# A change to a kernel

A Trainium2 kernel in raw Bass. Each change is traced through the code before it is run; then its result is given, and at the end why.

## The inputs

From the reference program:

~~~python
D_MODEL = 1024
BATCH = 1
SEQ = 1024
DEPTH = 1
N_MIXERS = 2
N_HGRN_LAYERS = (DEPTH + N_MIXERS - 1) // N_MIXERS
N_ATTN_LAYERS = (DEPTH - 1 + N_MIXERS - 1) // N_MIXERS
HGRN_HEAD_DIM = 128
HGRN_HEADS = D_MODEL // HGRN_HEAD_DIM
HGRN_CHUNK = 64
ATTN_HEADS = 16
ATTN_HEAD_DIM = D_MODEL // ATTN_HEADS
DILATED_GROUPS = ((128, 1), (512, 4), (2048, 16))
N_GROUPS = len(DILATED_GROUPS)
ATTN_BLOCK = 128
MLP_HIDDEN = 4 * D_MODEL
NORM_EPS = 1e-6
MIX_WIDTH = D_MODEL
CONV_WIDTH = MIX_WIDTH // 2
CONV_GROUPS = 8
CONV_K = 3
RET_WIDTH = MIX_WIDTH - CONV_WIDTH
RET_HEADS = 4
RET_HEAD_DIM = RET_WIDTH // RET_HEADS
RET_CHUNK = 128
ROPE_BASE = 10000.0
D_FF = 4 * D_MODEL
IN_COLS = 3 * CONV_WIDTH + 4 * RET_WIDTH
_drawn_inputs = setup_inputs
def setup_inputs(seed=0):
    out = dict(first_inputs(seed))
    for name, value in second_inputs(seed + 1).items():
        if name != "x":
            out[name + "_2"] = value
    return out
def setup_inputs(seed=0):
    import zlib
    import numpy as np
    out = dict(_drawn_inputs(seed))
    spreads = {}
    factors = {'hgrn_out_norm': 3.254, 'ret_norm_g_2': 3.215, 'norm_mlp': 2.721, 'conv_norm_g_2': 2.883}
    for name, (base, spread) in spreads.items():
        noise = np.random.default_rng([zlib.crc32(name.encode()), seed]).standard_normal(out[name].shape)
        drawn = base * np.exp(spread * noise) if base else spread * noise
        out[name] = __import__('jax').numpy.asarray(drawn.astype(out[name].dtype))
    for name, factor in factors.items():
        out[name] = (out[name] * factor).astype(out[name].dtype)
    return out
~~~

## The kernel

This version passes the check below. Parts that the changes do not touch are left out, as marked.

~~~python
from contextlib import ExitStack
import numpy as np
import concourse.bass as bass
from concourse import mybir
ALU = mybir.AluOpType
ACT = mybir.ActivationFunctionType
F32 = mybir.dt.float32
F32R = mybir.dt.float32r
U8 = mybir.dt.uint8
P = 128
D = 1024
S = 1024
KT = D // P
HALF = 512
NH = S // HALF
# ... lines 16 to 21 left out
WINO_GROUPS = 6
PAIRS = KT // 2
# ... lines 24 to 28 left out
MLP_PLAIN_UP = WINO + (WINO + PAIRS) * WINO_GROUPS - 2
MLP_PLAIN_DOWN = MLP_PLAIN_UP + KT - 2
MLP_UNITS = MLP_PLAIN_DOWN + KT
B11, T1, B21, B22, T3, T2, T4 = range(7)
A11, A12, S1, S2, S3, S4, A22 = range(7)
PAIR_PRODUCTS = 6 * PAIRS
# ... lines 35 to 44 left out
HG_ORDER = ("v", "L7", "L0", "k", "L1", "kv", "L2", "T", "L3", "o", "L4", "L5", "L6", "back")
# ... lines 46 to 49 left out
T_HGRN = T_NORM0 + 2
# ... lines 51 to 60 left out
def hgrn_step(n, name):
    order = HG_ORDER
    if isinstance(n, int):
        order = {1: HG_NEWER, HEADS1 + 1: HG_OLDER}.get(n, HG_ORDER)
        first = T_HGRN if n == 1 else T_HGRN2 + len(HG_ORDER) * (n - 2)
        return first + order.index(name)
# ... lines 67 to 78 left out
def step_number(step):
    if isinstance(step, int):
        return step
    n, stride, first = step
    return n * stride + first
def step_pair(step):
    return (step if isinstance(step, int) else step[2]) % 2
def earlier_uses(step, back=0):
    if isinstance(step, int):
        return (step + back) // 2
    n, stride, first = step
    return n * (stride // 2) + (first + back) // 2
def build(nc, stream, x_t, gains, conv_w, lower_bound, head_rows, head_scalars, rope, ident_in, ones_in, masks_in, out_t):
    with ExitStack() as ctx:
# ... lines 93 to 103 left out
        def sem(name):
            return ctx.enter_context(nc.semaphore(name))
        KB = 1024
        at_x, at_r0, at_r1 = room(32 * KB), room(64 * KB), room(64 * KB)
        x_res = place("x_res", [P, KT, S], at=at_x)
# ... lines 109 to 111 left out
        w_raw = place("w_raw", [P, 2, KT, P])
        w_hi = place("w_hi", [P, 2, KT, P], F32R)
        at_w_lo = room(8 * KB)
        w_lo = place("w_lo", [P, 2, KT, P], F32R, at=at_w_lo)
# ... lines 116 to 118 left out
        sq_sum = place("sq_sum", [P, NH, HALF], at=at_sum)
        g_in = place("g_in", [P, NH, HALF], at=at_sum)
# ... lines 121 to 127 left out
        sig = place("sig", [P, NH, HALF], at=at_sig)
        sq_sum_g = place("sq_sum_g", [P, NH, HALF], at=at_inv)
# ... lines 130 to 154 left out
        op_hi = [place(f"wino{n}_hi", [P, 2, HALF], F32R, at=at_r1 + n * 8 * KB) for n in range(7)]
        op_lo = [place(f"wino{n}_lo", [P, 2, HALF], F32R, at=at_r1 + n * 8 * KB + 4 * KB) for n in range(7)]
        op_raw = [place(f"wino{n}", [P, 2, HALF], at=at_r1 + n * 8 * KB + 4 * KB) for n in range(7)]
        a = at_r1 + 56 * KB
        more_hi = [place(f"w_more_hi{slot}", [P, 6, P], F32R, at=a + slot * 3 * KB) for slot in range(2)]
        at_s34 = (at_sig, a + 6 * KB)
        s34_lo = [place(f"w_s34_lo{slot}", [P, 4, P], F32R, at=at_s34[slot]) for slot in range(2)]
        s12 = [place(f"w_s12_{slot}", [P, 4, P], at=at_w_lo + (slot * KT + 4) * P * 4) for slot in range(2)]
        s34 = [place(f"w_s34_{slot}", [P, 4, P], at=at_s34[slot]) for slot in range(2)]
# ... lines 164 to 181 left out
        side_ps = ctx.enter_context(nc.psum_tensor("side_ps", [P, 2, S], F32))
        w_landed = [sem("w_landed0"), sem("w_landed1")]
        first_landed = [[sem(f"unit{u}_landed{part}") for part in range(3)] + [w_landed[u]] for u in range(2)]
# ... lines 185 to 188 left out
        high_begun = sem("high_begun")
        high_made = sem("high_made")
        w_split = sem("w_split")
        tiles_used = sem("tiles_used")
        prod = sem("prod")
        evac = sem("evac")
        side_done = sem("side_done")
        side_taken = [sem("side_taken_even"), sem("side_taken_odd")]
        gains_in = sem("gains_in")
        params_in = sem("params_in")
        tables_in = sem("tables_in")
        ret_consts_in = sem("ret_consts_in")
        x_landed = [[sem(f"x{half}_landed{k}") for k in range(KT)] for half in range(NH)]
# ... lines 202 to 207 stand in the diff
        t_made = sem("t_made")
        s_high = sem("s_high")
        s_ready = sem("s_ready")
        u_ready = sem("u_ready")
        u_high = sem("u_high")
        sq_ready = sem("sq_ready")
        norm_sum = sem("norm_sum")
        var_ready = sem("var_ready")
        root_ready = sem("root_ready")
        sq_added = sem("sq_added")
        h_high = sem("h_high")
        h_ready = sem("h_ready")
        q_sig, gates, g_sig = sem("q_sig"), sem("gates"), sem("g_sig")
# ... lines 221 to 236 left out
        bank_a = [side_ps[:, 0, 0:HALF], side_ps[:, 0, HALF:S]]
        bank_b = side_ps[:, 1, 0:HALF]
        bank_c = side_ps[:, 1, HALF:S]
# ... lines 240 to 243 left out
        LAST_ORDER = [(m, half) for m in range(KT - 2) for half in range(NH)]
        LAST_ORDER += [(m, half) for half in range(NH) for m in (KT - 2, KT - 1)]
        block = ctx.enter_context(nc.Block())
        @block.sync
        def _(sp):
            def load_unit(u, slot):
                sp.dma_start(w_raw[:, slot], stream[bass.ds(u, 1)].rearrange("u p k m -> (u p) k m")
                             ).then_inc(w_landed[slot], 16)
            def load_units(first, end):
                with sp.Fori(first // 2, end // 2) as i:
                    for slot in range(2):
                        sp.wait_ge(w_split, i * 2 + (slot - 1))
                        load_unit(i * 2 + slot, slot)
            def load_first(u, part):
                ks = slice(part * KT // 4, (part + 1) * KT // 4)
                sp.dma_start(w_raw[:, u, ks], stream[u, :, ks]).then_inc(first_landed[u][part], 16)
            def load_x(half, k):
                tok = slice(half * HALF, (half + 1) * HALF)
# ... lines 262 to 275 left out
            for k in range(KT):
                u = U_OUT1 + k
                sp.wait_ge(w_split, u - 1)
                load_unit(u, u % 2)
                sp.dma_start(x_res[:, k], x_t[k]).then_inc(x_again[k], 16)
            load_units(U_OUT1 + KT, UNITS)
            for half in range(NH):
                for k in range(KT):
                    tok = slice(half * HALF, (half + 1) * HALF)
                    sp.wait_ge(final_tile, half * KT + k + 1)
                    sp.dma_start(out_t[k, :, tok], x_res[:, k, tok]).then_inc(stored, 16)
            sp.wait_ge(stored, 16 * NH * KT)
        @block.gpsimd
        def _(pool):
            def split_unit(u, slot):
# ... lines 291 to 294 left out
                nc.gpsimd.tensor_copy(w_hi[:, slot], w_raw[:, slot]).then_inc(high_made, 1)
                pool.wait_ge(high_made, u + 1)
                for part in range(4):
                    ks = slice(part * KT // 4, (part + 1) * KT // 4)
                    low = nc.gpsimd.tensor_tensor(w_lo[:, slot, ks], w_raw[:, slot, ks],
                                                  w_hi[:, slot, ks].bitcast(F32), ALU.subtract)
                low.then_inc(w_split, 1)
            def split_after_late_start(u, slot, seen):
                pool.wait_ge(w_landed[slot], (u - slot) * 8 + 16)
                pool.wait_ge(tiles_used, seen)
                early, last = slice(0, KT - 1), slice(KT - 1, KT)
                nc.gpsimd.tensor_copy(w_hi[:, slot, early], w_raw[:, slot, early])
                pool.drain()
                nc.gpsimd.tensor_tensor(w_lo[:, slot, early], w_raw[:, slot, early],
                                        w_hi[:, slot, early].bitcast(F32), ALU.subtract)
                pool.wait_ge(prod, u * 2 - 2)
                nc.gpsimd.tensor_copy(w_hi[:, slot, last], w_raw[:, slot, last]).then_inc(high_made, 1)
                pool.drain()
                nc.gpsimd.tensor_tensor(w_lo[:, slot, last], w_raw[:, slot, last],
                                        w_hi[:, slot, last].bitcast(F32), ALU.subtract).then_inc(w_split, 1)
            def split_units(first, end):
                with pool.Fori(first // 2, end // 2) as i:
                    for slot in range(2):
                        split_unit(i * 2 + slot, slot)
            def split_pair(u, slot, q):
                pool.wait_ge(w_landed[slot], (u - slot) * 8 + 16)
                def low(dst, src, high, highs):
# ... lines 322 to 333 stand in the diff
                def pairs(u, q):
                    for p in range(PAIRS):
                        split_pair(u + p, p % 2, q + p)
                with pool.Fori(0, WINO_GROUPS - 1) as g:
                    for slot in range(2):
                        split_unit(g * 8 + (u0 + 4 + slot), slot)
                    pairs(g * 8 + (u0 + 6), g * PAIRS + first_group * PAIRS)
                    for slot in range(2):
                        split_unit(g * 8 + (u0 + 10 + slot), slot)
                for slot in range(2):
                    split_unit(u0 + MLP_PLAIN_UP - 6 + slot, slot)
                pairs(u0 + MLP_PLAIN_UP - 4, (first_group + WINO_GROUPS - 1) * PAIRS)
            for u in range(2):
                for part in range(4):
                    ks = slice(part * KT // 4, (part + 1) * KT // 4)
                    pool.wait_ge(first_landed[u][part], 16)
                    high = nc.gpsimd.tensor_copy(w_hi[:, u, ks], w_raw[:, u, ks])
                    if part < 3:
                        high.then_inc(first_high[u], 1)
                        pool.wait_ge(first_high[u], part + 1)
# ... lines 354 to 356 left out
                    low = nc.gpsimd.tensor_tensor(w_lo[:, u, ks], w_raw[:, u, ks], w_hi[:, u, ks].bitcast(F32),
                                                  ALU.subtract)
                    low.then_inc(first_split[u] if part < 3 else w_split, 1)
# ... lines 360 to 368 left out
            split_mlp(U_MLP2, WINO_GROUPS)
            split_units(U_MLP2 + MLP_PLAIN_UP, UNITS)
        @block.tensor
        def _(pe):
            def begin(u, slot, half):
                if half == 0:
                    pe.wait_ge(w_split, u + 1)
                if not (isinstance(u, int) and u < 2):
                    pe.wait_ge(evac, u * 2 + (half - 3))
            def tiles(slot, half, region, ks, count=None, into=None):
                into = prod_ps[:, 2 * slot + half] if into is None else into
                act = slice(half * HALF, (half + 1) * HALF)
                for k in ks:
                    if count is not None:
                        pe.wait_ge(*count(k, half))
                    w_h, w_l = w_hi[:, slot, k], w_lo[:, slot, k]
# ... lines 385 to 389 left out
            def product(u, slot, half, region, count=None, mid=None):
                begin(u, slot, half)
                tiles(slot, half, region, range(KT // 2), count)
                if mid is not None:
                    mid()
                tiles(slot, half, region, range(KT // 2, KT), count).then_inc(prod, 1)
            def by_tile_then_half(ready, before):
                return lambda k, half: (ready, before + (2 * k + half + 1))
# ... lines 398 to 407 left out
            def units(u0, pairs, region, first=0):
                with pe.Fori(first, pairs) as j:
                    for slot in range(2):
                        for half in range(NH):
                            product(j * 2 + (u0 + slot), slot, half, region)
# ... lines 413 to 427 left out
            def turn(pair, src, chunks=range(NB)):
                for c in chunks:
                    mm = nc.tensor.transpose(side_ps[:, pair, c * BLK:(c + 1) * BLK],
                                             src[:, c * BLK:(c + 1) * BLK], ident[:])
# ... lines 432 to 440 left out
            def sums(pair, squares, groups=slice(0, 1), chunks=range(NB), finished=True):
# ... lines 442 to 447 left out
            def spread(pair, which=0, wide=None, chunks=range(NB)):
                for c in chunks:
                    src = tok_rms[:, which, c, 0:1].to_broadcast([P, P]) if wide is None else wide[:, c]
                    mm = nc.tensor.transpose(side_ps[:, pair, c * BLK:(c + 1) * BLK], src, ident[:])
# ... lines 452 to 462 left out
            def stage_start(u, region, count, t_norm, sums_count, roots):
                product(u, 0, 0, region, count)
                norm_sums(t_norm, sums_count)
                product(u, 0, 1, region, count)
                norm_spread(t_norm + 1, roots)
                product(u + 1, 1, 0, region)
                product(u + 1, 1, 1, region)
            def hgrn_iteration(n, par, mid_start=False):
# ... lines 471 to 530 left out
                mids = [turn_v_and_last_level, turn_k, kv_then_second_level, lambda: newer_level(3), None,
# ... lines 532 to 534 left out
                for j, (uu, slot, half) in enumerate(slots):
                    if mid_start and j < 5:
                        continue
                    product(uu, slot, half, 0, mid=mids[j])
# ... lines 539 to 545 left out
            def tiles_as_split(u, count):
                for k in range(KT):
                    if k % 2 == 0 and k < 6:
                        pe.wait_ge(first_split[u], k // 2 + 1)
                    elif k == 6:
                        pe.wait_ge(w_split, u + 1)
# ... lines 552 to 557 left out
            pe.wait_ge(w_split, 3)
# ... lines 559 to 575 left out
            def weight(slot, which, kk):
                if which <= S2:
                    return w_hi[:, slot, 2 * which + kk], w_lo[:, slot, 2 * which + kk]
                if which == A22:
                    return more_hi[slot][:, 4 + kk], a22_lo[slot][:, kk]
                at = 2 * (which - S3) + kk
                return more_hi[slot][:, at], s34_lo[slot][:, at]
            def wino(into, slot, which, op, first):
                for kk in range(2):
                    w_h, w_l = weight(slot, which, kk)
                    a_h, a_l = op_hi[op][:, kk], op_lo[op][:, kk]
                    nc.tensor.matmul(into, w_h, a_h, start=first and kk == 0, stop=False, skip_group_check=not first)
                    nc.tensor.matmul(into, w_h, a_l, start=False, stop=False, skip_group_check=not first)
# ... lines 589 to 647 stand in the diff
                for half in range(NH):
                    product(u, 0, half, 1, by_tile_then_half(h_ready, h_before))
                for half in range(NH):
                    product(u + 1, 1, half, 1)
                units(u, KT // 2 - left, 1, 1)
            mlp(U_MLP1, 0, 32, 0, T_NORM1, 2, HEADS1 + 2)
            def ret_old(n, name):
                pair = all_taken(ret_step(n, name))
                if name == "v":
                    pe.wait_ge(v_t_ready, n + 1)
                    turn(pair, r_v_t)
                elif name == "kv":
                    blocks_128(pair, lambda c: r_k_t[:, c], lambda c: r_v[:, c], NB - 1)
# ... lines 661 to 684 left out
            def ret_iteration(n, par, first=False):
                u = n * 3 + U_IN2
                s0, s1 = par, 1 - par
                def old(name):
                    return None if first else lambda: ret_old(n - 1, name)
                count = by_tile_then_half(u_ready, 48) if first else None
                product(u, s0, 0, 0, count, mid=old("v"))
                if first:
# ... lines 693 to 695 left out
                product(u, s0, 1, 0, count, mid=(lambda: both_sums(1)) if first else None)
                if not first:
                    ret_old(n - 1, "o")
                product(u + 1, s1, 0, 0, mid=both_norms if first else None)
                product(u + 1, s1, 1, 0)
                product(u + 2, s0, 0, 0)
                if not first:
                    ret_new(n, "scores")
                product(u + 2, s0, 1, 0, mid=None if first else lambda: ret_old(n - 1, "back"))
                if first:
# ... lines 706 to 713 left out
            product(U_G2, 0, 0, 0, mid=lambda: ret_old(last_head, "v"))
            ret_old(last_head, "kv")
            product(U_G2, 0, 1, 0)
            ret_old(last_head, "o")
            product(U_G2 + 1, 1, 0, 0)
            product(U_G2 + 1, 1, 1, 0)
            product(U_G2 + 2, 0, 0, 0)
            ret_old(last_head, "back")
            product(U_G2 + 2, 0, 1, 0)
            for half in range(NH):
                product(U_G2 + 3, 1, half, 0)
            def conv_sums(j):
# ... lines 726 to 728 left out
                sums(t % 2, o_sq, slice(1, 3))
# ... lines 730 to 734 left out
            for j in range(CONV_TILES):
                for part in range(3):
                    u = U_CONV + 3 * j + part
                    product(u, u % 2, 0, 0)
                    if j and part == 1:
                        conv_spread(j - 1)
                    product(u, u % 2, 1, 0, mid=(lambda: conv_sums(j - 1)) if j and part == 0 else None)
# ... lines 742 to 745 left out
            mlp(U_MLP2, WINO_GROUPS, 80, 2 * KT, T_NORM3, 5, roots + 1, left=1)
# ... lines 747 to 750 left out
            product(UNITS - 2, 0, 0, 1)
            product(UNITS - 1, 1, 0, 1)
            product(UNITS - 2, 0, 1, 1, mid=lambda: end_sums(0))
            end_spread(0)
            product(UNITS - 1, 1, 1, 1)
# ... lines 756 to 758 left out
        def _(dve):
            def tokens(half):
                return slice(half * HALF, (half + 1) * HALF)
# ... lines 762 to 770 left out
            def factor(t, chunks=slice(0, NB)):
                nc.vector.tensor_scalar(one_norm[:, chunks], done_step(t)[:, chunks], 1.0 / D, EPS,
                                        ALU.mult, ALU.add).then_inc(taken(t), 1)
# ... lines 774 to 779 left out
            def scaled(dst, u, slot, half, product=None):
                wait_prod(u, half)
                nc.vector.tensor_tensor(dst, bank(slot, half) if product is None else product, inv_rms[:, tokens(half)], ALU.mult
# ... lines 783 to 786 left out
            def add_squares(half, slot, total, count):
                dve.wait_ge(sq_ready, count)
                return nc.vector.tensor_tensor(total[:, half], total[:, half], work[:, slot], ALU.add)
            def low_part(src, m, half, region, gain_row, count):
                dve.wait_ge(u_high, count)
                nc.vector.scalar_tensor_tensor(
                    lo[region][:, m, tokens(half)], src[:, m, tokens(half)], gain[:, gain_row, m:m + 1],
                    hi[region][:, m, tokens(half)].bitcast(F32), ALU.mult, ALU.subtract
# ... lines 795 to 804 left out
            nc.vector.tensor_tensor(lb[:, 1], lb[:, 0], lb[:, 0], ALU.subtract).then_inc(lb_step, 1)
# ... lines 806 to 814 left out
            nc.vector.tensor_tensor(lb[:, 3], lb[:, 2], lb[:, 2], ALU.subtract)
            add_first(KT + 1)
            dve.drain()
            nc.vector.tensor_scalar(lb[:, 4], lb[:, 3], -1.0, 1.0, ALU.mult, ALU.add)
# ... lines 819 to 834 left out
            def gate_mul(o, gain_row, h, half, count):
# ... lines 836 to 841 left out
                nc.vector.tensor_tensor(g_in[:, half], g_in[:, half], o[:, h, tokens(half)], ALU.mult
                                        ).then_inc(y_full, 1)
            def gate_low(h, half, count):
                dve.wait_ge(u_high, count)
                nc.vector.tensor_tensor(lo[1][:, h, tokens(half)], g_in[:, half],
                                        hi[1][:, h, tokens(half)].bitcast(F32), ALU.subtract
                                        ).then_inc(u_ready, 1)
            def norm_factor(count):
                dve.wait_ge(o_squared, count)
                nc.vector.tensor_reduce(one_norm, o_sq[:].rearrange("p (c v) -> p c v", c=NB),
                                        mybir.AxisListType.X, ALU.add)
                dve.drain()
                nc.vector.tensor_scalar(one_norm, one_norm, 1.0 / P, EPS, ALU.mult, ALU.add)
# ... lines 855 to 861 left out
            def hgrn_iteration(n, par):
# ... lines 863 to 905 left out
                def group(j):
# ... lines 907 to 910 left out
                    scaled(dst[:, tokens(j % 2)], u + j // 2, (par + j // 2) % 2, j % 2,
                           early_product if static and n == 0 and j == 4 else None)
                def second(j):
# ... lines 914 to 916 left out
                    elif j >= 4:
                        dve.wait_ge(q_sig, n * 2 + (j - 3))
                        q = h_q[par][:, tokens(j - 4)]
# ... lines 920 to 938 left out
                if older:
# ... lines 940 to 942 left out
                    for c in range(1, NB - 1):
                        dve.drain()
                        last = nc.vector.scalar_tensor_tensor(
                            h_state[:, c + 1], h_state[:, c], h_d[LEVELS - 1][:, c:c + 1], kv[:, c],
                            ALU.mult, ALU.add)
# ... lines 948 to 972 left out
                if project:
                    dve.wait_ge(gates, n * 2 + 2)
                    at = slice(n, n + 1) if static else bass.ds(n, 1)
                    nc.vector.tensor_scalar(h_d[0][:], h_d[0][:], lb[:, 4, at], lb[:, 3, at], ALU.mult, ALU.add)
# ... lines 977 to 998 left out
            for h in range(6, HEADS1):
                for half in range(NH):
                    gate(U_G1, ho, G_OUT1, h, half, 0, 16)
            def advance(u0, make_operand, gain_row, high_before, sq_before, reload=False, with_gain=False):
# ... lines 1003 to 1006 left out
                def finish(m, half, low_last=False):
                    n = 2 * m + half + 1
                    if make_operand and not low_last:
                        low_part(x_res, m, half, 0, gain_row, high_before + n)
# ... lines 1011 to 1015 left out
                    if make_operand and low_last:
                        low_part(x_res, m, half, 0, gain_row, high_before + n)
                for m in range(KT):
                    for half in range(NH):
# ... lines 1020 to 1022 left out
                        nc.vector.tensor_tensor(x_res[:, m, tokens(half)], bank(m % 2, half),
                                                x_res[:, m, tokens(half)], ALU.add).then_inc(evac, 1)
# ... lines 1025 to 1033 left out
            def mlp(u0, first_group, h_before, t_norm, finish):
                take_norm(t_norm)
                def relu(dst, u, slot, half):
                    wait_prod(u, half)
                    nc.vector.scalar_tensor_tensor(dst, bank(slot, half), 0.0, inv_rms[:, tokens(half)],
# ... lines 1039 to 1043 left out
                def low(op, g):
                    dve.wait_ge(s_high, g * 7 + (first_group * 7 + op + 1))
                    src = work[:, 0:2] if op == B11 else op_raw[op][:]
                    nc.vector.tensor_tensor(op_lo[op][:], src, op_hi[op][:].bitcast(F32), ALU.subtract
                                            ).then_inc(s_ready, 1)
                def combine(op, a, b, how):
                    nc.vector.tensor_tensor(op_raw[op][:], a, b, how).then_inc(t_made, 1)
                near_b11, near_b12 = work[:, 0:2], work[:, 2:4]
                def far_units(u, g):
                    far(u, 0, 0)
                    dve.wait_ge(h_sq, g * 8 + (first_group * 8 + 4))
                    combine(T1, near_b12, near_b11, ALU.subtract)
                    far(u, 0, 1)
                    low(B11, g)
                    far(u, 1, 0)
                    low(T1, g)
                    far(u, 1, 1)
# ... lines 1061 to 1074 stand in the diff
                    dve.drain()
                    combine(T2, op_raw[T3][:], near_b11, ALU.add)
                    dve.drain()
                    combine(T4, op_raw[B21][:], op_raw[T2][:], ALU.subtract)
                    dve.drain()
                    low(B21, g)
                    low(B22, g)
                    near(u, 0, 0)
                    low(T3, g)
# ... lines 1084 to 1114 stand in the diff
                    near(u0, 1, half)
                far_units(u0 + 2, 0)
                with dve.Fori(0, WINO_GROUPS - 1) as g:
                    near_units(g * 8 + (u0 + 4), g)
                    take_pairs(g * 8 + (u0 + 6), g)
                    far_units(g * 8 + (u0 + 10), g + 1)
                u = u0 + MLP_PLAIN_UP
                near_units(u - 6, WINO_GROUPS - 1)
                take_pairs(u - 4, WINO_GROUPS - 1)
                def plain_low(m, half, src):
                    dve.wait_ge(h_high, h_before + (2 * m + half + 1))
                    nc.vector.tensor_tensor(lo[1][:, m, tokens(half)], src,
                                            hi[1][:, m, tokens(half)].bitcast(F32), ALU.subtract
# ... lines 1128 to 1130 left out
                for m in range(2):
                    for half in range(NH):
                        plain_low(m, half, work[:, 2 * half + m])
                dve.drain()
                for m in range(2, KT):
                    for half in range(NH):
# ... lines 1137 to 1144 left out
            nc.vector.tensor_scalar(tok_rms[:, 0, :, 0], done_step(t)[:, 0:NB], 1.0 / D, EPS,
                                    ALU.mult, ALU.add).then_inc(taken(t), 1)
# ... lines 1147 to 1152 left out
            nc.vector.tensor_scalar(tok_rms[:, 1, :, 0], tok_rms[:, 1, :, 0], EPS, None, ALU.add)
# ... lines 1154 to 1164 left out
            lower, upper = slice(0, P // 2), slice(P // 2, P)
            def end_of_block1(*tiles):
                for m in tiles:
                    nc.vector.scalar_tensor_tensor(x_res[:, m], x_res[:, m], gain[:, G_END1, m:m + 1],
                                                   r_rms[:], ALU.mult, ALU.mult)
            def rotated(dst, u, slot, half):
                tok = tokens(half)
# ... lines 1172 to 1177 left out
                nc.vector.tensor_tensor(dst[:, tok], dst[:, tok], sig[:, half], ALU.add)
# ... lines 1179 to 1184 left out
            def ret_states(n):
# ... lines 1186 to 1188 left out
                for c in range(1, NB - 1):
                    dve.drain()
                    last = nc.vector.scalar_tensor_tensor(
                        r_state[:, c + 1], r_state[:, c], head_const(r_c1, n, C_CHUNK, C_CHUNK + 1), kv[:, c],
                        ALU.mult, ALU.add)
# ... lines 1194 to 1209 left out
            def ret_iteration(n, par, first=False):
                u, s0, s1 = n * 3 + U_IN2, par, 1 - par
                if not first:
                    ret_v(n - 1)
                rotated(r_q, u, s0, 0)
                if not first:
                    ret_states(n - 1)
                rotated(r_q, u, s0, 1)
                if not first:
                    ret_out(n - 1)
                dve.drain()
                if not first:
                    make_qx(n)
                rotated(r_k, u + 1, s1, 0)
                if not first:
# ... lines 1225 to 1228 left out
                if first:
# ... lines 1230 to 1233 left out
                scaled(r_v_t[:, tokens(0)], u + 2, s0, 0)
# ... lines 1235 to 1239 left out
                if not first:
                    ret_back(n - 1)
                scaled(r_v_t[:, tokens(1)], u + 2, s0, 1)
# ... lines 1243 to 1274 left out
            for half in range(NH):
                gate(U_G2, ro, G_OUT2, 3, half, G, H)
            def conv_factor(j):
                t = T_CONV + 2 * j
                nc.vector.tensor_scalar(tok_rms[:, 0].rearrange("p c g -> p (c g)"),
                                        done_step(t)[:, 0:2 * NB], 1.0 / CONV_GROUP, EPS,
                                        ALU.mult, ALU.add).then_inc(taken(t), 1)
# ... lines 1282 to 1288 left out
            def conv_y(j):
# ... lines 1290 to 1295 left out
                nc.vector.tensor_tensor(lo[1][:, tile], o_keep[:], hi[1][:, tile].bitcast(F32), ALU.subtract
# ... lines 1297 to 1300 left out
            for j in range(CONV_TILES):
# ... lines 1302 to 1309 left out
                for half in range(NH):
                    scaled(sig[:, half], u + 1, (u + 1) % 2, half)
                    dve.drain()
                    part = conv_u[:, 2 + half * HALF:2 + (half + 1) * HALF]
                    nc.vector.tensor_tensor(part, part, sig[:, half], ALU.mult)
# ... lines 1315 to 1318 left out
                for tap in (1, 2):
                    dve.drain()
                    nc.vector.scalar_tensor_tensor(o_keep[:], conv_u[:, tap:tap + S], cw[:, tap, j:j + 1],
                                                   o_keep[:], ALU.mult, ALU.add)
                for half in range(NH):
                    scaled(sig[:, half], u + 2, u % 2, half)
                    dve.drain()
                    nc.vector.tensor_tensor(o_keep[:, tokens(half)], o_keep[:, tokens(half)], sig[:, half],
# ... lines 1327 to 1333 left out
            def last_advance(u0):
                dve.drain()
                nc.vector.memset(sq_sum[:], 0.0)
                tokens_of = [slice(h * NB // 2, (h + 1) * NB // 2) for h in range(NH)]
                def take(n):
                    m, half = LAST_ORDER[n]
                    dve.wait_ge(prod, 2 * u0 + n + 1)
                    nc.vector.tensor_tensor(x_res[:, m, tokens(half)], bank(m % 2, half),
                                            x_res[:, m, tokens(half)], ALU.add).then_inc(evac, 1)
                def add(n):
# ... lines 1344 to 1349 left out
                def finals(half, tiles):
                    t = T_NORM4 + 2 * half + 1
                    rms = done_step(t)[:, tokens(half)]
                    for m in tiles:
                        nc.vector.scalar_tensor_tensor(
                            x_res[:, m, tokens(half)], x_res[:, m, tokens(half)], gain[:, G_FINAL, m:m + 1],
                            rms, ALU.mult, ALU.mult).then_inc(final_tile, 1)
                before_last = 2 * KT - 2
                for n in range(before_last):
                    take(n)
                    if n:
                        add(n - 1)
                add(before_last - 1)
                half_summed()
                factor(T_NORM4, tokens_of[0])
                take(before_last)
                finals(0, range(0, 4))
                add(before_last)
                finals(0, range(4, KT - 1))
                take(before_last + 1)
# ... lines 1370 to 1372 left out
                add(before_last + 1)
# ... lines 1374 to 1376 left out
            mlp(U_MLP2, WINO_GROUPS, 2 * KT, T_NORM3, last_advance)
        @block.scalar
        def _(act):
# ... lines 1380 to 1383 left out
            def tokens(half):
                return slice(half * HALF, (half + 1) * HALF)
# ... lines 1386 to 1388 left out
            def high_part(src, m, half, gain_row):
                nc.scalar.activation(hi[0][:, m, tokens(half)], src[:, m, tokens(half)], ACT.Copy,
                                     scale=gain[:, gain_row, m:m + 1]).then_inc(u_high, 1)
            def first_square(n):
                if n >= 4:
                    act.wait_ge(sq_added, n - 3)
                nc.scalar.activation(work[:, n % 4], x_in[:, n % KT, tokens(n // KT)], ACT.Square).then_inc(sq_ready, 1)
# ... lines 1396 to 1415 left out
            def high_y(h, half, y_before):
                act.wait_ge(y_full, y_before + 2 * h + half + 1)
                nc.scalar.activation(hi[1][:, h, tokens(half)], g_in[:, half], ACT.Copy).then_inc(u_high, 1)
# ... lines 1419 to 1453 left out
            def hgrn_iteration(n, par):
# ... lines 1455 to 1460 left out
                def q_sigmoid(half):
                    act.wait_ge(evac, g + (half + 5))
                    nc.scalar.activation(sig[:, half], h_q[par][:, tokens(half)], ACT.Sigmoid
                                         ).then_inc(q_sig, 1)
                def f_sigmoids(half):
                    act.wait_ge(evac, g + (half + 3))
                    nc.scalar.activation(h_d[0][:, tokens(half)], h_k[par][:, tokens(half)], ACT.Sigmoid)
                    nc.scalar.activation(h_k[par][:, tokens(half)], h_k[par][:, tokens(half)], ACT.Sigmoid,
# ... lines 1469 to 1544 left out
            def advance(u0, make_operand, gain_row, with_gain=False):
                for m in range(KT):
                    for half in range(NH):
                        act.wait_ge(evac, 2 * (u0 + m) + half + 1)
                        if make_operand:
                            high_part(x_res, m, half, gain_row)
                        slot = 2 * ((half + 1) % 2)
                        nc.scalar.activation(work[:, slot], x_res[:, m, tokens(half)], ACT.Square
                                             ).then_inc(sq_ready, 1)
                        if with_gain:
                            nc.scalar.activation(work[:, slot + 1], x_res[:, m, tokens(half)], ACT.Square,
                                                 scale=gain[:, G_END1, m:m + 1]).then_inc(sq_ready, 1)
            advance(U_OUT1, True, G_MLP1)
            def mlp(u0, first_group, count, finish):
# ... lines 1559 to 1566 left out
                def high(op):
                    src = work[:, 0:2] if op == B11 else op_raw[op][:]
                    nc.scalar.activation(op_hi[op][:], src, ACT.Copy).then_inc(s_high, 1)
                def high_made_of(op, g, made):
                    act.wait_ge(t_made, g * 4 + (first_group * 4 + made))
                    high(op)
                def far_units(u, g):
                    far_square(u, 0, 0)
                    act.drain()
                    high(B11)
                    far_square(u, 0, 1)
                    high_made_of(T1, g, 1)
                    far_square(u, 1, 0)
                    act.drain()
                    high(B21)
                    far_square(u, 1, 1)
                    act.drain()
                    high(B22)
                def weight_highs(u, p, g):
                    slot = p % 2
# ... lines 1587 to 1595 stand in the diff
                        act.wait_ge(down_prod,
                                    g * PAIR_PRODUCTS + (first_group * PAIR_PRODUCTS + pair_index(p - 2, "P4")))
                    nc.scalar.activation(more_hi[slot][:, 4:6], w_raw[:, slot, 6:8], ACT.Copy).then_inc(w_high, 1)
                def near_units(u, g, to_combine=True):
                    high_made_of(T3, g, 2)
                    high_made_of(T2, g, 3)
                    high_made_of(T4, g, 4)
                    for m in range(2):
                        for half in range(NH):
                            squared = near_square(u, m, half)
                            if to_combine:
                                squared.then_inc(h_sq, 1)
                        weight_highs(u + 2 + m, m, g)
                    for p in range(2, PAIRS):
                        weight_highs(u + 2 + p, p, g)
                for m in range(2):
                    for half in range(NH):
                        near_square(u0, m, half).then_inc(h_sq, 1)
                far_units(u0 + 2, 0)
                with act.Fori(0, WINO_GROUPS - 1) as g:
# ... lines 1616 to 1618 left out
                near_units(u - 6, WINO_GROUPS - 1, False)
                def plain_high(m, half, src):
                    nc.scalar.activation(hi[1][:, m, tokens(half)], src, ACT.Copy).then_inc(h_high, 1)
                act.wait_ge(down_prod, (first_group + WINO_GROUPS) * PAIR_PRODUCTS)
                for m in range(2):
                    for half in range(NH):
                        plain_high(m, half, work[:, 2 * half + m])
                for m in range(2, KT):
                    for half in range(NH):
# ... lines 1628 to 1643 left out
            for half in range(NH):
# ... lines 1645 to 1652 left out
            for h in range(2, HEADS2):
                for half in range(NH):
# ... lines 1655 to 1663 left out
            def last_squares(u0):
                for n, (m, half) in enumerate(LAST_ORDER):
                    act.wait_ge(evac, 2 * u0 + n + 1)
                    nc.scalar.activation(work[:, 2 * ((n + 1) % 2)], x_res[:, m, tokens(half)], ACT.Square
# ... lines 1668 to 1670 left out
            mlp(U_MLP2, WINO_GROUPS, roots + 1, last_squares)
def pair_index(p, name):
    first = ("P1", "P5", "P6", "P2", "P3")
    later = ("P1", "P5", "P4 of last", "P6", "P2", "P3")
    if name == "P4":
        return len(first) + len(later) * p + 3 if p < PAIRS - 1 else PAIR_PRODUCTS
    return first.index(name) + 1 if p == 0 else len(first) + len(later) * (p - 1) + later.index(name) + 1
# ... lines 1678 to 1699 left out
    half = P // 2
# ... lines 1701 to 1708 left out
def kernel(**inputs):
# ... lines 1710 to 1714 left out
    blocks = [(a["hgrn_w_in"][0], 0, part * D + h * P) for h in range(HEADS1) for part in (2, 1, 0)]
# ... lines 1716 to 1722 left out
    def mlp_units(w1, w2):
        units = [up_unit(w1, tile) for tile in range(WINO)]
        for g in range(WINO_GROUPS):
            tile = (g + 1) * WINO
            units += [up_unit(w1, tile), up_unit(w1, tile + 1)]
            units += [pair_unit(w2, g, p) for p in range(PAIRS)]
            units += [up_unit(w1, tile + 2), up_unit(w1, tile + 3)]
        units += [up_unit(w1, tile) for tile in range(WINO * (WINO_GROUPS + 1), FF // P)]
        return units + [unit(w2, WINO_GROUPS * WINO_K, m * P) for m in range(KT)]
# ... lines 1732 to 1734 left out
    blocks += [(a["w_in_2"], 0, 3 * conv + part * HEADS2 * P + h * P) for h in range(HEADS2) for part in range(3)]
    blocks += [(a["w_in_2"], 0, 3 * conv + 3 * HEADS2 * P + h * P) for h in range(HEADS2)]
    blocks += [(a["w_in_2"], 0, part * conv + j * P) for j in range(CONV_TILES) for part in (1, 2, 0)]
# ... lines 1738 to 1772 left out
~~~

## The check

Each version is built for the chip and then run in the instruction-level simulator with its race detector on. The run must end, and the outputs must be finite and agree with the reference within bounds. A version can fail by a data race, a semaphore race, a deadlock, NaN or inf, wrong values, a read of memory that it has not written, or a refusal by the build. The simulator fills memory that was never written with NaN and refuses most reads of bytes that still belong to an earlier tile.

## Change 1, to the kernel above

~~~diff
--- before.py
+++ after.py
@@ -202,6 +202,7 @@
         x_again = [sem(f"x_again{k}") for k in range(KT)]
         w_sum = sem("w_sum")
         w_high = sem("w_high")
+        w_parts = sem("w_parts")
         down_prod = sem("down_prod")
         down_taken = sem("down_taken")
         h_sq = sem("h_sq")
@@ -322,12 +323,13 @@
                     pool.wait_ge(w_high, q * 4 + highs)
                     return nc.gpsimd.tensor_tensor(dst, src, high.bitcast(F32), ALU.subtract)
                 for ks in (slice(0, 2), slice(2, 4)):
-                    low(w_lo[:, slot, ks], w_raw[:, slot, ks], w_hi[:, slot, ks], 1)
-                for n in range(2):
-                    ks = slice(4 + 2 * n, 6 + 2 * n)
-                    low(w_lo[:, slot, ks], s12[slot][:, 2 * n:2 * n + 2], w_hi[:, slot, ks], 2)
+                    part = low(w_lo[:, slot, ks], w_raw[:, slot, ks], w_hi[:, slot, ks], 1)
+                part.then_inc(w_parts, 1)
+                low(w_lo[:, slot, 4:6], s12[slot][:, 0:2], w_hi[:, slot, 4:6], 2).then_inc(w_parts, 1)
+                low(w_lo[:, slot, 6:8], s12[slot][:, 2:4], w_hi[:, slot, 6:8], 3).then_inc(w_parts, 1)
                 for ks in (slice(0, 2), slice(2, 4)):
-                    low(s34_lo[slot][:, ks], s34[slot][:, ks], more_hi[slot][:, ks], 3)
+                    part = low(s34_lo[slot][:, ks], s34[slot][:, ks], more_hi[slot][:, ks], 3)
+                part.then_inc(w_parts, 1)
                 low(a22_lo[slot][:], w_raw[:, slot, 6:8], more_hi[slot][:, 4:6], 4).then_inc(w_split, 1)
                 pool.sem_inc(high_made, 1)
             def split_mlp(u0, first_group):
@@ -589,59 +591,68 @@
                     mm = nc.tensor.matmul(into, w_l, a_h, start=False, stop=kk == 1, skip_group_check=not first)
                 return mm
             def mlp(u0, first_group, before, h_before, t_norm, count, roots, left=0):
+                def ready(g, n):
+                    pe.wait_ge(s_ready, g * 7 + (first_group * 7 + n + 1))
+                def weights(g, p, part):
+                    pe.wait_ge(w_parts, g * (4 * PAIRS) + (first_group * 4 * PAIRS + 4 * p + part))
+                def free(g, p, name):
+                    pe.wait_ge(down_taken, g * PAIR_PRODUCTS + (first_group * PAIR_PRODUCTS + pair_index(p, name)))
+                def first(g, p):
+                    weights(g, p, 1)
+                    if p == 0:
+                        ready(g, B11)
+                    if p >= 2:
+                        free(g, p - 2, "P4")
+                    wino(bank_a[p % 2], p % 2, A11, B11, True).then_inc(down_prod, 1)
                 def fourth(u, p):
+                    pe.wait_ge(w_split, u + (p + 1))
                     pe.wait_ge(evac, (u + p) * 2 + 2)
                     wino(bank_a[p % 2], p % 2, A22, T4, False).then_inc(down_prod, 1)
                 def pairs(u, g):
-                    def ready(n):
-                        pe.wait_ge(s_ready, g * 7 + (first_group * 7 + n + 1))
-                    def free(p, name):
-                        pe.wait_ge(down_taken, g * PAIR_PRODUCTS + (first_group * PAIR_PRODUCTS + pair_index(p, name)))
                     for p in range(PAIRS):
                         slot = p % 2
-                        pe.wait_ge(w_split, u + (p + 1))
+                        if p:
+                            first(g, p)
+                        weights(g, p, 2)
                         if p == 0:
-                            ready(B11)
-                        if p >= 2:
-                            free(p - 2, "P4")
-                        wino(bank_a[p % 2], slot, A11, B11, True).then_inc(down_prod, 1)
-                        if p == 0:
-                            ready(T1)
+                            ready(g, T1)
                         else:
-                            free(p - 1, "P3")
+                            free(g, p - 1, "P3")
                         wino(bank_b, slot, S1, T1, True).then_inc(down_prod, 1)
                         if p == 1:
-                            ready(T4)
+                            ready(g, T4)
                         if p:
                             fourth(u, p - 1)
                         if p == 0:
-                            ready(T2)
-                        free(p, "P1")
+                            ready(g, T2)
+                        weights(g, p, 3)
+                        free(g, p, "P1")
                         wino(bank_a[p % 2], slot, S2, T2, False).then_inc(down_prod, 1)
                         if p:
-                            free(p - 1, "P2")
+                            free(g, p - 1, "P2")
                         wino(bank_c, slot, A12, B21, True).then_inc(down_prod, 1)
-                        free(p, "P5")
+                        weights(g, p, 4)
+                        free(g, p, "P5")
                         wino(bank_b, slot, S4, B22, False).then_inc(down_prod, 1)
-                        free(p, "P6")
+                        free(g, p, "P6")
                         wino(bank_a[p % 2], slot, S3, T3, False).then_inc(prod, 2)
-                def up(u, slot, mid=None):
-                    product(u, slot, 0, 0, mid=mid)
-                    product(u, slot, 1, 0)
+                def up(u, slot, mids=(None, None)):
+                    for half in range(NH):
+                        product(u, slot, half, 0, mid=mids[half])
                 stage_start(u0, 0, by_tile_then_half(u_ready, before), t_norm, count, roots)
                 up(u0 + 2, 0)
                 up(u0 + 3, 1)
                 with pe.Fori(0, WINO_GROUPS - 1) as g:
                     up(g * 8 + (u0 + 4), 0)
-                    up(g * 8 + (u0 + 5), 1)
+                    up(g * 8 + (u0 + 5), 1, (None, lambda: first(g, 0)))
                     pairs(g * 8 + (u0 + 6), g)
-                    up(g * 8 + (u0 + 10), 0, mid=lambda: fourth(g * 8 + (u0 + 6), PAIRS - 1))
+                    up(g * 8 + (u0 + 10), 0, (lambda: fourth(g * 8 + (u0 + 6), PAIRS - 1), None))
                     up(g * 8 + (u0 + 11), 1)
                 u = u0 + MLP_PLAIN_UP
                 up(u - 6, 0)
-                up(u - 5, 1)
+                up(u - 5, 1, (None, lambda: first(WINO_GROUPS - 1, 0)))
                 pairs(u - 4, WINO_GROUPS - 1)
-                up(u, 0, mid=lambda: fourth(u - 4, PAIRS - 1))
+                up(u, 0, (lambda: fourth(u - 4, PAIRS - 1), None))
                 for n in range(1, KT - 2):
                     up(u + n, n % 2)
                 u = u0 + MLP_PLAIN_DOWN
@@ -1061,14 +1072,21 @@
                 def weight_sums(u, slot):
                     dve.wait_ge(w_landed[slot], (u - slot) * 8 + 16)
                     dve.wait_ge(prod, u * 2 - 2)
-                    raw, made, made_34 = w_raw[:, slot], s12[slot], s34[slot]
+                    raw, made = w_raw[:, slot], s12[slot]
                     nc.vector.tensor_tensor(made[:, 0:2], raw[:, 4:6], raw[:, 6:8], ALU.add)
-                    nc.vector.tensor_tensor(made_34[:, 0:2], raw[:, 0:2], raw[:, 4:6], ALU.subtract)
                     dve.drain()
-                    nc.vector.tensor_tensor(made[:, 2:4], made[:, 0:2], raw[:, 0:2], ALU.subtract)
+                    nc.vector.tensor_tensor(made[:, 2:4], made[:, 0:2], raw[:, 0:2], ALU.subtract
+                                            ).then_inc(w_sum, 1)
+                def more_weight_sums(slot):
+                    raw, made = w_raw[:, slot], s34[slot]
+                    nc.vector.tensor_tensor(made[:, 0:2], raw[:, 0:2], raw[:, 4:6], ALU.subtract)
                     dve.drain()
-                    nc.vector.tensor_tensor(made_34[:, 2:4], raw[:, 2:4], made[:, 2:4], ALU.subtract
+                    nc.vector.tensor_tensor(made[:, 2:4], raw[:, 2:4], s12[slot][:, 2:4], ALU.subtract
                                             ).then_inc(w_sum, 1)
+                def take(g, p, name, m, half, src):
+                    dve.wait_ge(down_prod, g * PAIR_PRODUCTS + (first_group * PAIR_PRODUCTS + pair_index(p, name)))
+                    nc.vector.tensor_tensor(x_res[:, m, tokens(half)], src, x_res[:, m, tokens(half)],
+                                            ALU.add).then_inc(down_taken, 1)
                 def near_units(u, g):
                     dve.wait_ge(h_sq, g * 8 + (first_group * 8 + 8))
                     combine(T3, op_raw[B22][:], near_b12, ALU.subtract)
@@ -1084,31 +1102,34 @@
                     low(T2, g)
                     near(u, 0, 1)
                     weight_sums(u + 2, 0)
+                    more_weight_sums(0)
                     low(T4, g)
                     near(u, 1, 0)
+                    take(g, 0, "P1", 0, 0, bank_a[0])
                     near(u, 1, 1)
-                    weight_sums(u + 3, 1)
                 def take_pairs(u, g):
-                    def take(p, name, m, half, src):
-                        dve.wait_ge(down_prod, g * PAIR_PRODUCTS + (first_group * PAIR_PRODUCTS + pair_index(p, name)))
-                        nc.vector.tensor_tensor(x_res[:, m, tokens(half)], src, x_res[:, m, tokens(half)],
-                                                ALU.add).then_inc(down_taken, 1)
                     for p in range(PAIRS):
                         m, a = 2 * p, bank_a[p % 2]
-                        take(p, "P1", m, 0, a)
-                        take(p, "P5", m + 1, 1, bank_b)
                         if p:
-                            take(p - 1, "P4", m - 1, 0, bank_a[1 - p % 2])
-                        take(p, "P6", m, 1, a)
-                        take(p, "P2", m, 0, bank_c)
+                            take(g, p, "P1", m, 0, a)
+                            if p < PAIRS - 1:
+                                more_weight_sums(1 - p % 2)
+                        take(g, p, "P5", m + 1, 1, bank_b)
+                        if p == 0:
+                            weight_sums(u + 1, 1)
+                            more_weight_sums(1)
+                        else:
+                            take(g, p - 1, "P4", m - 1, 0, bank_a[1 - p % 2])
+                        take(g, p, "P6", m, 1, a)
+                        take(g, p, "P2", m, 0, bank_c)
                         dve.drain()
-                        take(p, "P3", m, 1, bank_b)
+                        take(g, p, "P3", m, 1, bank_b)
                         dve.wait_ge(prod, (u + p) * 2 + 2)
                         nc.vector.tensor_tensor(x_res[:, m + 1, tokens(1)], a, x_res[:, m + 1, tokens(1)],
                                                 ALU.add).then_inc(evac, 2)
                         if p < PAIRS - 2:
                             weight_sums(u + (p + 2), p)
-                    take(PAIRS - 1, "P4", KT - 1, 0, bank_a[(PAIRS - 1) % 2])
+                    take(g, PAIRS - 1, "P4", KT - 1, 0, bank_a[(PAIRS - 1) % 2])
                 for half in range(NH):
                     near(u0, 0, half)
                 for half in range(NH):
@@ -1587,9 +1608,10 @@
                     act.wait_ge(w_landed[slot], (u - slot) * 8 + 16)
                     act.wait_ge(prod, u * 2 - 2)
                     nc.scalar.activation(w_hi[:, slot, 0:4], w_raw[:, slot, 0:4], ACT.Copy).then_inc(w_high, 1)
-                    act.wait_ge(w_sum, g * PAIRS + (first_group * PAIRS + p + 1))
+                    act.wait_ge(w_sum, g * (2 * PAIRS) + (first_group * 2 * PAIRS + 2 * p + 1))
                     nc.scalar.activation(w_hi[:, slot, 4:8], s12[slot][:], ACT.Copy
                                          ).then_inc(w_high, 1)
+                    act.wait_ge(w_sum, g * (2 * PAIRS) + (first_group * 2 * PAIRS + 2 * p + 2))
                     nc.scalar.activation(more_hi[slot][:, 0:4], s34[slot][:], ACT.Copy
                                          ).then_inc(w_high, 1)
                     if p >= 2:
~~~

### Trace

1. The hunks in order.
 - A new semaphore `w_parts`.
 - Pool `split_pair`: `w_parts` is incremented after w_lo 0:4, after w_lo 4:6, after w_lo 6:8 (which now waits for highs 3, before 2) and after s34_lo.
 - PE: `first(g, 0)` into bank_a[0] moves into the middle of half 1 of the preceding up unit. The `w_split` wait moves from each pair's head to `fourth`, and partial weight waits are added.
 - DVE: the sums are split in two, with two `w_sum` increments per pair. P1 of pair 0 is taken in `near_units`, and the sums for pair 1 move behind P5 of pair 0.
 - ScalarE: two `w_sum` waits per pair, with period 2*PAIRS.

2. Weight counts. PAIRS = 4. Pool gives four `w_parts` per pair, so 16 per group. PE waits for g*16 + first_group*16 + 4p + part. Group 0 pair 0 waits for 1..4, pair 3 for 13..16; in the second MLP (first_group 6) the base is 96, which equals 6*16. These agree.

3. `w_sum` order on DVE. `near_units` gives 1, 2 (pair 0). Iteration 0 gives 3, 4 (pair 1) and at its end 5 (pair 2). Iteration 1 gives 6 by `more_weight_sums(1 - 1%2)` = slot 0, then 7 (pair 3). Iteration 2 gives 8, slot 1. Iteration 3 has `p < PAIRS - 1` false. ScalarE waits for 2p+1 and 2p+2, so 1..8 belong to the right pairs.

4. Which part covers which operand? `weight` puts A11, A12, S1, S2 at tiles 0:2, 2:4, 4:6, 6:8. Part 1 follows w_lo 0:4, so it covers A11 and A12. Part 2 covers S1, part 3 S2, part 4 S3 and S4. A22 reads more_hi 4:6 and a22_lo, behind `pe.wait_ge(w_split, u + (p + 1))`. The high halves are covered as well, because Pool waited on `w_high` before each low. The first low of a two-low part has no increment, but each Q7 core reaches the second only after its share of the first, and completion needs all cores.

5. Aliasing of s12. `s12[slot]` starts at at_w_lo + (slot*8+4)*512, which is w_lo tiles 4..7. Writing w_lo 6:8 therefore destroys s12 2:4, which `more_weight_sums` still reads. Could Pool be first? Its wait is for highs 3, ScalarE's third high follows `w_sum` 2p+2, and that increment sits on the very instruction that reads s12 2:4. Writing w_lo 4:6 kills s12 0:2, whose readers are the DVE subtract (w_sum 2p+1) and ScalarE's second high; highs 2 follows both. The changed 3 is what keeps this safe.

6. Same-engine reads on DVE. In `near_units`, `more_weight_sums(0)` follows `weight_sums` directly. Its first instruction reads only raw tiles and writes s34 0:2; `dve.drain()` then stands before s12 2:4 is read. In `weight_sums`, made 0:2 is drained before it is used. Both reads are ordered.

7. Overwriting s34 and s12. `more_weight_sums` has no wait of its own. Pair 2 in slot 0: `weight_sums(u+2, 0)` waited for prod 2(u+2)-2 = 2u+2, the increment on pair 0's S3 product, its last reader of s34_lo. Pair 1: prod 2u means unit u-1, the last slot 1 user, is complete. Landing was awaited by the same DVE queue.

8. The removed `w_split` wait: prod of pair p no longer implies a22_lo is finished. Who needed that? The reload of w_raw waits on `w_split` itself. ScalarE and DVE work on the slot's next unit waits on `w_landed`, which follows the reload. more_hi 4:6 for p >= 2 waits on P4, and `fourth` now waits on `w_split`. A reload during `more_weight_sums` is impossible too: w_split needs w_high 4, after w_high 3, after its w_sum.

9. Early `first(g, 0)`: are the operands and bank ready? It waits for part 1 and `ready(g, B11)`. B11's high and low come from `far_units`, before this near stage. bank_a[0] in the previous group ends with P4 of pair 2. DVE takes that before P6 of pair 3, and PE's S3 of pair 3 waits `free(g, p, "P6")`. In group 0 the norm's use of the bank precedes B11's low on DVE. bank_a[1] last held P4 of pair 3, taken before the next `far_units`, hence before ready B11. Product banks are in prod_ps, so start=True clears bits elsewhere.

10. Deadlock around P1 of pair 0. With u the first near unit, DVE has `near(u,1,0)`, the P1 take, `near(u,1,1)`. PE issues P1 after half the tiles of product(u+1,1,1), whose begin needs evac 2u only. P1 needs Pool part 1, then ScalarE's first high in `weight_highs(u+2, 0)`, which comes after the squares of m = 0 and needs prod 2u+2. ScalarE's squares of m = 1 come later and are not needed. Pool's earlier work is splitting units u and u+1, which PE has already begun. The full body of `near` is not printed, but its prod wait for (1,0) is met before P1. No cycle.

11. Deadlock later. PE's P5 of pair 0 needs part 2, from sums already made. DVE then takes P5 and makes pair 1's sums; pair 0's P6, P2, P3 and S3 need nothing from pair 1. Pair 2 part 3 needs w_sum 6, after P1 of pair 1, which needs only part 1 of pair 1. Pair 3 needs w_sum 7 and 8: the end of iteration 1 and P1 of pair 2. ScalarE's wait for P4 of pair 0 before pair 2's fourth high meets `fourth(u, 0)` issued in trip 1, needing w_split of pair 0. All progress.

12. Product counts. PE order is P1 P5 P6 P2 P3, then P1 P5 P4-of-last P6 P2 P3 three times, then P4: 5+18+1 = 24 = 6*PAIRS. DVE takes in the same order, P1 of pair 0 now first from `near_units`. The S3 product stays on `prod`, and `evac` gains 2 per pair.

13. x_res and collisions. P1 and P2 of a pair both update x_res[m, half 0]. P2's take waits for a product issued after `free(g, p, "P1")`, so the first update has completed. While DVE reads bank_a[0] for P1 of pair 0, PE writes prod_ps or bank_b; its next write to bank_a[0] is S2, behind that `free`. P5 and the final add meet likewise behind `free(g, p, "P5")`.

14. Names and legality. `take`, `first`, `weights`, `free` and `ready` are defined at mlp level before use and accept a register or integer g. `up` unpacks two mids, called while tracing. No operand kind or buffer is new. One semaphore is added against the 256 on the core, of which some are reserved; the full count lies in left-out lines, though the printed ones are below that.

15. Weighing: no fault was found. The riskiest new access is Pool's in-place write of w_lo 6:8 over s12 2:4 while DVE makes the s34 sums late; `low(w_lo[:, slot, 6:8], s12[slot][:, 2:4], w_hi[:, slot, 6:8], 3)` closes it. The version is expected to pass.

Verdict before the run: it passes the check (chance of passing: 90 in 100).

### Result

The version passed the check. It also gave the right result on a Trainium2 chip.

## Why change 1 passed

A near version failed with a data race:

~~~text
RaceCondition: Single-core race (core 0)
WRITE(w_lo_57) without proper synchronization with prior op READ(w_s12_0_120) which is DVE instruction #600, but this WRITE is only synchronized with DVE instructions through #598.
Prior Instruction I-10401 : DVE TensorTensor out=[dt.float32@w_s34_0_122_set+256:[[512, 128], [1, 256]]] in=[dt.float32@w_raw_55_set+256:[[2048, 128], [1, 256]], dt.float32@w_s12_0_120_set+256:[[512, 128], [1, 256]]] op=AluOpType.subtract  update:S[w_sum]++1
[cut]
~~~

From that version to this one:

~~~diff
--- before.py
+++ after.py
@@ -326,8 +326,6 @@
                     part = low(w_lo[:, slot, ks], w_raw[:, slot, ks], w_hi[:, slot, ks], 1)
                 part.then_inc(w_parts, 1)
-                for n in range(2):
-                    ks = slice(4 + 2 * n, 6 + 2 * n)
-                    part = low(w_lo[:, slot, ks], s12[slot][:, 2 * n:2 * n + 2], w_hi[:, slot, ks], 2)
-                part.then_inc(w_parts, 1)
+                low(w_lo[:, slot, 4:6], s12[slot][:, 0:2], w_hi[:, slot, 4:6], 2).then_inc(w_parts, 1)
+                low(w_lo[:, slot, 6:8], s12[slot][:, 2:4], w_hi[:, slot, 6:8], 3).then_inc(w_parts, 1)
                 for ks in (slice(0, 2), slice(2, 4)):
                     part = low(s34_lo[slot][:, ks], s34[slot][:, ks], more_hi[slot][:, ks], 3)
@@ -597,5 +595,5 @@
                     pe.wait_ge(s_ready, g * 7 + (first_group * 7 + n + 1))
                 def weights(g, p, part):
-                    pe.wait_ge(w_parts, g * (3 * PAIRS) + (first_group * 3 * PAIRS + 3 * p + part))
+                    pe.wait_ge(w_parts, g * (4 * PAIRS) + (first_group * 4 * PAIRS + 4 * p + part))
                 def free(g, p, name):
                     pe.wait_ge(down_taken, g * PAIR_PRODUCTS + (first_group * PAIR_PRODUCTS + pair_index(p, name)))
@@ -628,4 +626,5 @@
                         if p == 0:
                             ready(g, T2)
+                        weights(g, p, 3)
                         free(g, p, "P1")
                         wino(bank_a[p % 2], slot, S2, T2, False).then_inc(down_prod, 1)
@@ -633,5 +632,5 @@
                             free(g, p - 1, "P2")
                         wino(bank_c, slot, A12, B21, True).then_inc(down_prod, 1)
-                        weights(g, p, 3)
+                        weights(g, p, 4)
                         free(g, p, "P5")
                         wino(bank_b, slot, S4, B22, False).then_inc(down_prod, 1)
~~~

The version holds because Pool's in-place write follows the last reader of the bytes. `s12[slot]` is placed at tiles 4 to 7 of `w_lo`, so writing `w_lo[:, slot, 6:8]` destroys `s12[slot][:, 2:4]`. The second subtract of `more_weight_sums` still reads these bytes and carries the pair's second `w_sum` increment. ScalarE waits for that count (`+ 2 * p + 2`) before its third `w_high` increment, and `low(..., s12[slot][:, 2:4], w_hi[:, slot, 6:8], 3)` waits for the third. This chain comes from the code.

The near version wrote both `s12` parts with highs 2. ScalarE's second high follows only the first `w_sum` of the pair. Its message names DVE #600 (I-10401), the subtract with `w_s12_0` as input and `update:S[w_sum]++1`, as the prior read, while the write of `w_lo_57` is ordered only through #598. The writing instruction is not printed; it is likely the `n = 1` low, which overlaps that read. The near version on a chip: not run. The other differing lines split `w_parts` into four increments per pair, so PE's S1 product need not wait for the later S2 low part.

The trace in hindsight. The forecast was right. Step 5 decided it: it found the overlay of `s12` on `w_lo` and named the changed 3 as what keeps it safe, which is the line the near version lacked. Recounts agree: 16 `w_parts` per group, base 96, `w_sum` 1 to 8, 24 products. Steps 9 (the norm's use of the bank), 10 (the body of `near`) and 14 (the semaphore total) rested partly on left-out lines. The pass shows that the build accepts the semaphores and that the run ends, and the chip run gave the right result.

To carry over. When a producer's sums are split into stages with separate increments, and a buffer is overwritten in place through an alias, check that the overwriting engine waits for the stage of the last reader, not merely for the stage that made its own input.
